# A change to a kernel

A Trainium2 kernel in raw Bass. Each change is traced through the code before it is run; then its result is given, and at the end why.

## The inputs

From the reference program:

~~~python
D_MODEL = 1024
BATCH = 1
SEQ = 512
DEPTH = 2
DEC_BATCH = 1
DEC_SEQ = 256
PAST_LEN = 128
N_META = 16
BLOCK = 128
WINDOW = 128
N_HEADS = 8
N_KV_HEADS = 2
GQA_GROUP = N_HEADS // N_KV_HEADS
HEAD_DIM = 64
Q_DIM = N_HEADS * HEAD_DIM
KV_DIM = N_KV_HEADS * HEAD_DIM
POOL_DIM = D_MODEL // 2
POOL_WINDOWS = (2, 4, 8, 16)
N_POOL_GROUPS = len(POOL_WINDOWS)
POOL_GROUP = POOL_DIM // N_POOL_GROUPS
IN_DIM = Q_DIM + 2 * KV_DIM + POOL_DIM
MIX_DIM = Q_DIM + POOL_DIM
N_FOURIER_GROUPS = 4
FOURIER_GROUP = D_MODEL // N_FOURIER_GROUPS
D_FF = 2816
N_EVEN = (DEPTH + 1) // 2
N_ODD = DEPTH // 2
EPS = 1e-6
NEG_INF = -1e30
kernel_name = "hybrid_bidir_swa_pool_fnet_encoder"
_drawn_inputs = setup_inputs
def setup_inputs(seed: int = 0) -> dict:
    key = jax.random.key(seed)
    ks = jax.random.split(key, 20)
    f32 = jnp.float32
    def nrm(k, shape, scale):
        return jax.random.normal(k, shape, f32) * scale
    def gain(k, shape):
        return 1.0 + 0.02 * jax.random.normal(k, shape, f32)
    return {
        "x_prompt": nrm(ks[0], (BATCH, SEQ, D_MODEL), 1.0),
        "x_sample": nrm(ks[1], (DEC_BATCH, DEC_SEQ, D_MODEL), 1.0),
        "meta_tokens": nrm(ks[2], (N_META, D_MODEL), 1.0),
        "norm_ffn1": gain(ks[3], (DEPTH, D_MODEL)),
        "ffn1_w_gate": nrm(ks[4], (DEPTH, D_MODEL, D_FF), D_MODEL ** -0.5),
        "ffn1_w_up": nrm(ks[5], (DEPTH, D_MODEL, D_FF), D_MODEL ** -0.5),
        "ffn1_w_down": nrm(ks[6], (DEPTH, D_FF, D_MODEL), D_FF ** -0.5),
        "norm_mix": gain(ks[7], (DEPTH, D_MODEL)),
        "w_in_ap": nrm(ks[8], (N_EVEN, D_MODEL, IN_DIM), D_MODEL ** -0.5),
        "attn_sink": nrm(ks[9], (N_EVEN, N_HEADS), 0.5),
        "pool_w": nrm(ks[10], (N_EVEN, N_POOL_GROUPS, POOL_GROUP, POOL_GROUP), POOL_GROUP ** -0.5),
        "pool_scale": gain(ks[11], (N_EVEN, POOL_DIM)),
        "w_out_ap": nrm(ks[12], (N_EVEN, MIX_DIM, D_MODEL), MIX_DIM ** -0.5),
        "w_out_fourier": nrm(ks[13], (N_ODD, D_MODEL, D_MODEL), D_MODEL ** -0.5),
        "norm_ffn2": gain(ks[14], (DEPTH, D_MODEL)),
        "ffn2_w_gate": nrm(ks[15], (DEPTH, D_MODEL, D_FF), D_MODEL ** -0.5),
        "ffn2_w_up": nrm(ks[16], (DEPTH, D_MODEL, D_FF), D_MODEL ** -0.5),
        "ffn2_w_down": nrm(ks[17], (DEPTH, D_FF, D_MODEL), D_FF ** -0.5),
        "norm_final": gain(ks[18], (D_MODEL,)),
    }
def setup_inputs(seed=0):
    import zlib
    import numpy as np
    out = dict(_drawn_inputs(seed))
    spreads = {}
    factors = {'norm_ffn1': 5.222,
     'norm_mix': 3.657,
     'attn_sink': 60.352,
     'pool_scale': 5.024,
     'norm_ffn2': 6.078,
     'norm_final': 8.391}
    for name, (base, spread) in spreads.items():
        noise = np.random.default_rng([zlib.crc32(name.encode()), seed]).standard_normal(out[name].shape)
        drawn = base * np.exp(spread * noise) if base else spread * noise
        out[name] = __import__('jax').numpy.asarray(drawn.astype(out[name].dtype))
    for name, factor in factors.items():
        out[name] = (out[name] * factor).astype(out[name].dtype)
    return out
~~~

## The kernel

This version passes the check below. Parts that the changes do not touch are left out, as marked.

~~~python
from contextlib import ExitStack
from dataclasses import dataclass
import numpy as np
import concourse.bass as bass
from concourse import mybir
from concourse.alu_op_type import AluOpType as ALU
P = 128
D_MODEL, D_FF, N_META = 1024, 2816, 16
L_PROMPT, L_SAMPLE = 512 + N_META, 256 + N_META
SEQS = ((0, L_PROMPT), (L_PROMPT, L_SAMPLE))
T = L_PROMPT + L_SAMPLE
TH = T // 2
KD = D_MODEL // P
KP = KD // 2
FF_TILES = D_FF // P
EPS = 1e-6
N_HEADS, HEAD_DIM, WINDOW = 8, 64, 128
POOL_WINDOWS = (2, 4, 8, 16)
NEG_INF = -1e30
PAD = 8
POOL_AT = (PAD, PAD + L_PROMPT + 2 * PAD)
POOL_W = T + 4 * PAD
ATT_TILES = [(s0, L, t, min(P, L - t)) for s0, L in SEQS for t in range(0, L, P)]
SCORES = 8
KEYS = 3 * P
FT = [(106, [0, 106, 212, 318, L_PROMPT - 106]), (92, [0, 92, L_SAMPLE - 92])]
FT_TILES = [(SEQS[s][0] + t, FT[s][0], s) for s in range(2) for t in FT[s][1]]
FOLD = [L // 2 + 2 for _, L in SEQS]
NF = sum(FOLD)
GROUP = 256
DCOL = GROUP + 2
MX = 66
NORMS = ("ffn1_0", "mix_0", "ffn2_0", "ffn1_1", "mix_1", "ffn2_1", "final")
NORM_FFN = {"ffn1_0": 0, "ffn2_0": 1, "ffn1_1": 2, "ffn2_1": 3}
N_FFN = 4
S0 = L_PROMPT
FFN_TOKENS = (
# ... lines 38 to 42 left out
FFN_COLS = [sum(n for _, n in bank_runs[0]) for bank_runs in FFN_TOKENS]
CHUNKS = (5, 5, 6, 6)
CHUNK_AT = (0, 5, 10, 16)
CMAX = max(CHUNKS)
CHUNK_OF = [c for c, n in enumerate(CHUNKS) for _ in range(n)]
PRODUCTS = ("P1", "P5", "P6", "P3", "P7", "P2", "P4")
WEIGHT_OF = ("A11", "S1", "S2", "S4", "S3", "A12", "A22")
FORM_OF = ("B11", "T1", "T2", "B22", "T3", "B21", "N4")
FORM_AT = {"N4": 0, "B11": 1, "T1": 2, "T2": 3, "B22": 4, "T3": 5, "B21": 6}
QUARTER = KP * P
QUARTER_AT = {"A11": 0, "A21": QUARTER, "A12": 2 * QUARTER, "A22": 3 * QUARTER}
NS = 6
SUM_AHEAD, HI_AHEAD, LO_AHEAD = 5, 4, 3
RAW_COLS = 4 * QUARTER
N_IN = 10
N_TABLE = 4
FK = 9
# ... lines 60 to 65 left out
W_UNITS = []
LOADS = []
LAST_UNIT = {}
GU = [[0] * FF_TILES for _ in range(N_FFN)]
DN = [[[0] * KD for _ in CHUNKS] for _ in range(N_FFN)]
WIN, WOUT, WF = [], [], []
# ... lines 72 to 88 left out
def parts_of(n):
    return (3, n - 3)
def plan_square(name, first_units, blocks):
    for r in range(blocks):
        first_units.append(len(W_UNITS))
        for half in range(2):
            W_UNITS.append(Unit("raw", len(LOADS), (r % 2) * 2 * QUARTER + half * QUARTER, QUARTER))
        if r % 2:
            LOADS.append(((name, r // 2), RAW_COLS))
            LAST_UNIT[len(LOADS) - 1] = len(W_UNITS) - 1
# ... lines 99 to 103 left out
TABLE_LOAD = len(LOADS)
# ... lines 105 to 114 left out
N_UNITS = len(W_UNITS)
N_LOADS = len(LOADS)
SUM_AT, FOLD_AT = {}, {}
for _n, _u in enumerate(W_UNITS):
    if _u.kind[0] == "S":
        SUM_AT[_n] = len(SUM_AT) + 1
    elif _u.kind in ("even", "odd"):
        FOLD_AT[_n] = len(FOLD_AT) + 1
FULL_AT = [16 * (n // 2 + 1) for n in range(N_LOADS)]
LATE = (1, 3)
ADD_AT, HI_AT, LO_AT = {}, {}, {}
# ... lines 126 to 143 left out
LAST_IN_CHUNK = [j + 1 == FF_TILES or CHUNK_OF[j + 1] != CHUNK_OF[j] for j in range(FF_TILES)]
# ... lines 145 to 149 left out
def build(nc, x, gains, sinks, ident_in, alibi_in, edges_in, pool_w_in, tables, gate_up, down5, down6,
          w_in, w_out, w_fourier, y):
    f32, f32r = mybir.dt.float32, mybir.dt.float32r
    ACT = mybir.ActivationFunctionType
    ctx = ExitStack()
    def sb(name, shape, dt=f32):
        return ctx.enter_context(nc.sbuf_tensor(name, shape, dt))
    def scope(tensors):
        own = ExitStack()
        out = [own.enter_context(nc.sbuf_tensor(name, shape, dt)) for name, shape, dt in tensors]
        own.close()
        return out
    def sem(name):
        return ctx.enter_context(nc.semaphore(name))
    def as32(ap):
        return ap.bitcast(f32)
# ... lines 166 to 176 left out
    (w_lo, xf_hi, xf_lo, act_hi, act_lo, g0, g1, up, p5) = scope([
        ("w_lo", [P, NS, QUARTER], f32r),
        ("xf_hi", [P, 7, KP, TH], f32r), ("xf_lo", [P, 7, KP, TH], f32r),
        ("act_hi", [P, CMAX, T], f32r), ("act_lo", [P, CMAX, T], f32r),
        ("g0", [P, T], f32), ("g1", [P, T], f32), ("up", [P, T], f32), ("p5", [P, TH], f32)])
    gate = (g0, g1)
    (w_sum, _, xf32, _, act32, square, sum_sq, diag, b12) = scope([
        ("w_sum", [P, NS, QUARTER], f32),
        ("xf_hi_", [P, 7, KP, TH], f32), ("xf32", [P, 7, KP, TH], f32),
        ("act_hi_", [P, CMAX, T], f32), ("act32", [P, CMAX, T], f32),
        ("square", [P, T], f32), ("sum_sq", [P, T], f32), ("diag", [P, KD * 100], f32),
        ("b12", [P, TH], f32)])
# ... lines 189 to 199 left out
    CS = 2 * (5 * FOLD[0] + 3 * FOLD[1])
# ... lines 201 to 210 left out
    banks = ctx.enter_context(nc.psum_tensor("banks", [P, 8, 512], f32))
    AUX, STAT = 4, 6
    SUM53, OWN2 = 2, 3
    def slot(s, cols=TH):
        return banks[:, 2 * s:2 * s + 2, 0:cols]
    def two(ap):
        return ap.rearrange("p (b t) -> p b t", b=2)
# ... lines 218 to 220 left out
    raw_full = [sem(f"raw_full{s}") for s in range(2)]
    sum_made = sem("sum_made")
    fold_done = sem("fold_done")
    w_hi_done = sem("w_hi_done")
    w_ready = sem("w_ready")
    table_hi = sem("table_hi")
    table_done = sem("table_done")
    unit_done = sem("unit_done")
# ... lines 229 to 261 left out
    def norm_of(stage):
        return NORMS.index(stage)
    BCAST_NORMS = [0, 1, 2, 3, 5, 6]
    PLAIN = [norm_of("mix_0"), norm_of("mix_1")]
    def wait_table(engine, r):
        engine.wait_ge(raw_full[(TABLE_LOAD + r) % 2], FULL_AT[TABLE_LOAD + r])
    def raw_cols(u):
        return raw[u.load % 2][:, u.at:u.at + u.cols]
    def quarter(u, name):
        return raw[u.load % 2][:, QUARTER_AT[name]:QUARTER_AT[name] + QUARTER]
    def token_parts(f):
        out = []
        for half, bank_runs in enumerate(FFN_TOKENS[f]):
            c = 0
            for t, n in bank_runs:
                out.append((half, c, t, n))
                c += n
        return out
    @block.sync
    def _(sp):
        def source(what):
            if what[0] == "gate_up":
                return gate_up[what[1], what[2]]
            if what[0] == "down":
                _, f, c, i = what
                return down5[f, c, i] if c < 2 else down6[f, c - 2, i]
            return {"w_in": w_in, "w_out": w_out, "tables": tables, "w_fourier": w_fourier}[what[0]][what[1]]
        for n, (what, cols) in enumerate(LOADS):
            if n >= 2:
                before = n - 2
                if TABLE_LOAD <= before < TABLE_LOAD + N_TABLE:
                    sp.wait_ge(table_done, before - TABLE_LOAD + 1)
                else:
                    sp.wait_ge(w_ready, LAST_UNIT[before] + 1)
            sp.dma_start(raw[n % 2][:, 0:cols], source(what)).then_inc(raw_full[n % 2], 16)
            if what == ("w_in", 2):
                sp.wait_ge(unit_done, WIN[0])
                for dst, src in ((alibi, alibi_in), (edges, edges_in), (pool_w, pool_w_in)):
                    sp.dma_start(dst[:].rearrange("p a b -> p (a b)") if len(dst.shape) == 3 else
                                 dst[:].rearrange("p a b c d -> p (a b c d)"), src[:, :]).then_inc(mix_in, 16)
        for k in range(KD):
            sp.wait_ge(y_done, k + 1)
            sp.dma_start(y[:, k * T:(k + 1) * T], h[:, k, :]).then_inc(y_out, 16)
        sp.wait_ge(y_out, 16 * KD)
# ... lines 306 to 336 left out
    CD_ORDER = [("cd", 0), ("cd", 1), ("pd", 0), ("cd", 2), ("pd", 1), ("cd", 3), ("pd", 2),
                ("pd", 3), ("px", 4)]
    TABLE_COLS = {1: (0, 4 * FOLD[0]), 2: (4 * FOLD[0], 8 * FOLD[0]),
                  3: (8 * FOLD[0], 10 * FOLD[0] + 6 * FOLD[1])}
    FIRST_CD = (0, 1, 2, 3, 4, 5, 7)
    def cd_bank(cd):
        return FIRST_CD[cd] if cd < len(FIRST_CD) else cd % 4
    def cs_at(tile, part):
        if tile < 5:
            return (2 * tile + part) * FOLD[0]
        return 10 * FOLD[0] + (2 * (tile - 5) + part) * FOLD[1]
    UNITS = [(i, hd) for i in range(len(ATT_TILES)) for hd in range(N_HEADS)]
    def keys_of(i):
        s0, L, t, rows = ATT_TILES[i]
        return max(0, t - P), min(L, t + 2 * P)
    @block.gpsimd
    def _(pool):
        nc.gpsimd.memset(ones[:, :], 1.0).then_inc(setup_done, 1)
        nc.gpsimd.memset(minus_half[:, :], -0.5).then_inc(setup_done, 1)
        pool.wait_ge(setup_done, 2)
        def power(i):
            pool.wait_ge(var_done, i + 1)
            if i == norm_of("mix_1"):
                for s, (rows, at) in enumerate(FT):
                    c = slice(0, 5) if s == 0 else slice(5, 8)
                    last = nc.gpsimd.tensor_tensor(rstd_tok[0:rows, c], var[0:rows, c],
                                                   minus_half[0:rows, c], ALU.pow)
            else:
                last = nc.gpsimd.tensor_tensor(rstd_tok[0:100, :], var[0:100, :],
                                               minus_half[0:100, :], ALU.pow)
            last.then_inc(rstd_tok_done, 1)
        chain = [0]
        def then(ins):
            chain[0] += 1
            ins.then_inc(pool_chain, 1)
            pool.wait_ge(pool_chain, chain[0])
        power(norm_of("ffn1_0"))
        pool.wait_ge(unit_done, WIN[0])
        for a, b in ((0, PAD), (PAD + L_PROMPT, POOL_AT[1]), (POOL_AT[1] + L_SAMPLE, POOL_W)):
            nc.gpsimd.memset(u_pad[:, :, a:b], 0.0).then_inc(pad_done, 1)
        power(norm_of("mix_0"))
        pool.wait_ge(mix_in, 48)
        for g, w in enumerate(POOL_WINDOWS):
            pool.wait_ge(pad_done, 3)
            pool.wait_ge(in_evac, g + 1)
            u = u_pad[:, g, :]
            lo, hi = 1, POOL_W
            then(nc.gpsimd.tensor_tensor(pool_a[:, lo:hi], u[:, lo - 1:hi - 1], u[:, lo:hi], ALU.add))
            src, dst, size = pool_a, pool_b, 2
            while size < w:
                q = size // 2
                then(nc.gpsimd.tensor_tensor(dst[:, lo + q:hi - q], src[:, lo:hi - 2 * q],
                                             src[:, lo + 2 * q:hi], ALU.add))
                lo, hi, size = lo + q, hi - q, 2 * size
                src, dst = dst, src
            ends = (POOL_AT[0] + L_PROMPT - PAD, POOL_AT[1] + L_SAMPLE - PAD)
            for side, (a, b) in enumerate((POOL_AT, ends)):
                part = src[:, a:b + PAD].rearrange("p c -> p c")
                for s, at in enumerate((a, b)):
                    last = nc.gpsimd.tensor_tensor(src[:, at:at + PAD], src[:, at:at + PAD],
                                                   edges[:, g, s, side, :], ALU.mult)
                    if not (side and s):
                        last.then_inc(pool_chain, 1)
                        chain[0] += 1
            then(last)
            a, b = POOL_AT[0], POOL_AT[1] + L_SAMPLE
            then(nc.gpsimd.tensor_scalar(dst[:, a:b], src[:, a:b], 1.0 / w, None, ALU.mult))
            nc.gpsimd.tensor_tensor(u[:, a:b], dst[:, a:b], u[:, a:b], ALU.subtract)\
                .then_inc(pooled_done, 1)
            pool.wait_ge(pooled_done, g + 1)
        power(norm_of("ffn2_0"))
        power(norm_of("ffn1_1"))
        pool.wait_ge(unit_done, WF[0])
        nc.gpsimd.memset(as32(yx_hi[:, :, :]), 0.0).then_inc(yx_zero, 1)
        nc.gpsimd.memset(as32(yx_lo[:, :, :]), 0.0).then_inc(yx_zero, 1)
        power(norm_of("mix_1"))
        pool.wait_ge(yx_zero, 2)
        def fold(m):
            for n in (WF[m], WF[m] + 2):
                u = W_UNITS[n]
                pool.wait_ge(raw_full[u.load % 2], FULL_AT[u.load])
                pool.wait_ge(unit_done, n - NS + 1)
                a, b = raw[u.load % 2][:, 0:4 * P], raw[u.load % 2][:, 4 * P:8 * P]
                if u.kind == "even":
                    nc.gpsimd.tensor_tensor(w_sum[:, n % NS, :], a, b, ALU.add).then_inc(fold_done, 1)
                else:
                    nc.gpsimd.tensor_tensor(w_sum[:, n % NS, :], b, a, ALU.subtract).then_inc(fold_done, 1)
        cd = 0
        for kind, g in CD_ORDER:
            if kind == "cd":
                cd += 1
                pool.wait_ge(cd_done, 8 * cd)
                for (dst, src) in ((yx_hi, y_hi), (yx_lo, y_lo)):
                    for s, (rows, _) in enumerate(FT):
                        c = slice(0, 5) if s == 0 else slice(5, 8)
                        last = nc.gpsimd.tensor_copy(dst[0:rows, c, g:g + 1],
                                                     src[0:rows, g % 2, c, GROUP:GROUP + 1])
                        last.then_inc(yx_done, 1)
        for m in (0, 1):
            fold(m)
        for m in range(KD):
            if 1 <= m < KD - 1:
                fold(m + 1)
            pool.wait_ge(odd_done, m + 1)
            half = L_PROMPT // 2 + 1
            fwd, bwd = h[:, m, 0:half], h[:, m, half:L_PROMPT]
            nc.gpsimd.tensor_tensor(fwd, fwd, odd[:, 0:half], ALU.add).then_inc(odd_added, 1)
            nc.gpsimd.tensor_tensor(bwd, bwd, odd[:, half - 2:0:-1], ALU.subtract)\
                .then_inc(odd_added, 1)
        power(norm_of("ffn2_1"))
        power(norm_of("final"))
    @block.scalar
    def _(act):
        A = nc.scalar
        made = [0]
        def weight_hi(n):
            u = W_UNITS[n]
            if u.kind in ("even", "odd"):
                act.wait_ge(fold_done, FOLD_AT[n])
                source = w_sum[:, n % NS, 0:u.cols]
            elif u.kind[0] == "S":
                act.wait_ge(sum_made, SUM_AT[n])
                source = w_sum[:, n % NS, 0:u.cols]
            else:
                act.wait_ge(raw_full[u.load % 2], FULL_AT[u.load])
                source = raw_cols(u)
            if n >= NS:
                act.wait_ge(unit_done, n - NS + 1)
            A.activation(w_hi[:, n % NS, 0:u.cols], source, ACT.Copy).then_inc(w_hi_done, 1)
        def weights_to(k, limit=N_UNITS):
            while made[0] <= min(k + HI_AHEAD, limit - 1):
                weight_hi(made[0])
                made[0] += 1
        def table_part(r):
            wait_table(act, r)
            source = raw[(TABLE_LOAD + r) % 2]
            if r == 0:
                act.wait_ge(act_ready, 3 * FF_TILES)
                A.activation(dft_hi[:, :, :], source[:, 0:2 * DCOL].rearrange("p (a b) -> p a b", a=2),
                             ACT.Copy).then_inc(table_hi, 1)
            else:
                act.wait_ge(unit_done, WF[0])
                a, b = TABLE_COLS[r]
                rows = FT[0][0]
                A.activation(cs_hi[0:rows, a:b], source[0:rows, 0:b - a], ACT.Copy).then_inc(table_hi, 1)
        def squares(i, m):
            if m == 0:
                if i:
                    act.wait_ge(stat_done, i)
                A.activation(sum_sq[:, :], h[:, m, :], ACT.Square).then_inc(sq_done, 1)
            else:
                if 7 * i + m > 1:
                    act.wait_ge(sum_done, 7 * i + m - 1)
                A.activation(square[:, :], h[:, m, :], ACT.Square).then_inc(sq_done, 1)
        def plain_hi(i, m):
            A.activation(xn_hi[:, m, :], h[:, m, :], ACT.Copy,
                         scale=gain[:, i * KD + m:i * KD + m + 1]).then_inc(xn_hi_done, 1)
        def gained_tile(f, m):
# ... lines 495 to 497 left out
            for half, c, t, n in token_parts(f):
# ... lines 499 to 504 left out
                last = A.activation(out, h[:, m, t:t + n], ACT.Copy,
                                    scale=gain[:, i * KD + m:i * KD + m + 1])
            last.then_inc(gained, 1)
        def form_high(f, form, k):
            C = FFN_COLS[f]
            if form[0] == "B":
                act.wait_ge(gained, f * KD + 2 * k + (1 if form == "B11" else 2))
            else:
                act.wait_ge(form_added, ADD_AT[f, form, k])
            A.activation(xf_hi[:, FORM_AT[form], k, 0:C], xf32[:, FORM_AT[form], k, 0:C], ACT.Copy)\
                .then_inc(form_hi, 1)
        def form_high_all(f, form):
            C = FFN_COLS[f]
            if form[0] == "B":
                act.wait_ge(gained, (f + 1) * KD)
            else:
                act.wait_ge(form_added, ADD_AT[f, form, KP - 1])
            A.activation(xf_hi[:, FORM_AT[form], :, 0:C], xf32[:, FORM_AT[form], :, 0:C], ACT.Copy)\
                .then_inc(form_hi, 1)
        def norm_tile(i, m, next_unit=None):
            if NORMS[i] in NORM_FFN:
                f, k = NORM_FFN[NORMS[i]], m // 2
                if m % 2 == 0:
                    squares(i, m)
                    gained_tile(f, m)
                    form_high(f, "B11", k)
                else:
                    gained_tile(f, m)
                    form_high(f, "T1", k)
                    squares(i, m)
                    for form in ("T2", "B22", "T3", "B21", "N4"):
                        form_high(f, form, k)
                        if next_unit is not None and form in ("T2", "T3"):
                            next_unit += 1
                            weights_to(next_unit)
            else:
                if i != norm_of("final"):
                    plain_hi(i, m)
                squares(i, m)
        def gate_silu(J, cols):
            A.activation(gate[J % 2][:, cols], gate[J % 2][:, cols], ACT.Silu)
        def ffn(f, norm_after):
            C = FFN_COLS[f]
            W = 2 * C
            for c, n_tiles in enumerate(CHUNKS):
                for j in range(CHUNK_AT[c], CHUNK_AT[c] + n_tiles):
# ... lines 551 to 553 left out
                    weights_to(n0)
                    act.wait_ge(unit_done, n0 + 1)
                    if J >= 2:
                        act.wait_ge(prod_done, J - 1)
# ... lines 558 to 564 left out
                    weights_to(n0 + 1)
                    act.wait_ge(unit_done, n0 + 2)
                    if J:
                        act.wait_ge(up2_done, J)
# ... lines 569 to 571 left out
                    weights_to(n0 + 2)
                    act.wait_ge(unit_done, n0 + 3)
                    A.activation(g[:, C:W], banks[:, acc, 0:C], ACT.Copy).then_inc(copied, 1)
                    if not first:
# ... lines 576 to 579 left out
                    weights_to(n0 + 4)
                    act.wait_ge(unit_done, n0 + 5)
                    if J:
                        act.wait_ge(prod_done, J)
                    if j == 0:
                        act.wait_ge(bcast_done, BCAST_NORMS.index(
                            norm_of(("ffn1_0", "ffn2_0", "ffn1_1", "ffn2_1")[f])) + 1)
                    A.activation(up[:, C:W], banks[:, acc, 0:C], ACT.Copy).then_inc(copied, 1)
# ... lines 588 to 600 left out
                D = (f * len(CHUNKS) + c) * KD
# ... lines 602 to 666 left out
        def out_hi(i):
            s0, L, t, rows = ATT_TILES[i]
            act.wait_ge(quad_out, 2 * i + 2)
            A.activation(xn_hi[:, 0:4, s0 + t:s0 + t + rows],
                         banks[:, 5 + i % 3, :].rearrange("p (k r) -> p k r", k=4)[:, :, 0:rows],
                         ACT.Copy).then_inc(mix_hi_done, 1)
        NQ = len(ATT_TILES) * 2
# ... lines 674 to 687 left out
        for m in range(KD):
# ... lines 689 to 692 left out
            gained_tile(1, m)
        act.wait_ge(unit_done, WOUT[KD - 1] + 2)
        for n, form in enumerate(FORM_OF):
            form_high_all(1, form)
# ... lines 697 to 704 left out
        for kind, g in CD_ORDER:
# ... lines 706 to 726 left out
        for m in range(KD):
            act.wait_ge(unit_done, WF[m] + 3)
            if m:
                act.wait_ge(odd_added, 2 * m)
                act.wait_ge(odd_sample, m)
            A.activation(odd[:, :], banks[:, 2 * (m % 2) + 1, 0:NF], ACT.Copy).then_inc(odd_done, 1)
            weights_to(WF[m] + 4 if m < KD - 2 else WF[m] + 3)
            act.wait_ge(four_added, m + 1)
            squares(norm_of("ffn2_1"), m)
            gained_tile(3, m)
        for n, form in enumerate(FORM_OF):
            form_high_all(3, form)
            if n < 3:
                weights_to(GU[3][0] + n)
        ffn(3, norm_of("final"))
    @block.vector
    def _(dve):
        V = nc.vector
        summed, made = [0], [0]
        def weight_sum(n):
            u, out = W_UNITS[n], w_sum[:, n % NS, :]
            if n >= NS:
                dve.wait_ge(unit_done, n - NS + 1)
            dve.wait_ge(raw_full[u.load % 2], FULL_AT[u.load])
            if u.kind == "S1":
                ins = V.tensor_tensor(out, quarter(u, "A21"), quarter(u, "A22"), ALU.add)
            elif u.kind == "S2":
                dve.wait_ge(sum_made, SUM_AT[n - 1])
                ins = V.tensor_tensor(out, w_sum[:, (n - 1) % NS, :], quarter(u, "A11"), ALU.subtract)
            elif u.kind == "S4":
                dve.wait_ge(sum_made, SUM_AT[n - 1])
                ins = V.tensor_tensor(out, quarter(u, "A12"), w_sum[:, (n - 1) % NS, :], ALU.subtract)
            else:
                ins = V.tensor_tensor(out, quarter(u, "A11"), quarter(u, "A21"), ALU.subtract)
            ins.then_inc(sum_made, 1)
        def weight_lo(n):
            u = W_UNITS[n]
            dve.wait_ge(w_hi_done, n + 1)
            source = raw_cols(u) if u.kind in ("raw", "A11", "A12", "A22") else w_sum[:, n % NS, 0:u.cols]
            V.tensor_tensor(w_lo[:, n % NS, 0:u.cols], source, as32(w_hi[:, n % NS, 0:u.cols]),
                            ALU.subtract).then_inc(w_ready, 1)
        def weights_to(k, limit=N_UNITS):
            while made[0] <= min(k + LO_AHEAD, limit - 1):
                while summed[0] <= min(made[0] - LO_AHEAD + SUM_AHEAD, limit - 1):
                    if W_UNITS[summed[0]].kind[0] == "S":
                        weight_sum(summed[0])
                    summed[0] += 1
                weight_lo(made[0])
                made[0] += 1
        def first_sums():
            for n in range(SUM_AHEAD - LO_AHEAD):
                if W_UNITS[n].kind[0] == "S":
                    weight_sum(n)
                summed[0] += 1
        def table_part(r):
            dve.wait_ge(table_hi, r + 1)
            source = raw[(TABLE_LOAD + r) % 2]
            if r == 0:
                V.tensor_tensor(dft_lo[:, :, :], source[:, 0:2 * DCOL].rearrange("p (a b) -> p a b", a=2),
                                as32(dft_hi[:, :, :]), ALU.subtract).then_inc(table_done, 1)
            else:
                a, b = TABLE_COLS[r]
                rows = FT[0][0]
                V.tensor_tensor(cs_lo[0:rows, a:b], source[0:rows, 0:b - a],
                                as32(cs_hi[0:rows, a:b]), ALU.subtract).then_inc(table_done, 1)
        def add_square(i, m):
            if m:
                dve.wait_ge(sq_done, i * KD + m + 1)
                if m > 1:
                    dve.wait_ge(sum_done, 7 * i + m - 1)
                V.tensor_tensor(sum_sq[:, :], sum_sq[:, :], square[:, :], ALU.add).then_inc(sum_done, 1)
        def plain_lo(i, m):
            dve.wait_ge(xn_hi_done, PLAIN.index(i) * KD + m + 1)
            V.scalar_tensor_tensor(xn_lo[:, m, :], h[:, m, :], gain[:, i * KD + m:i * KD + m + 1],
                                   as32(xn_hi[:, m, :]), ALU.mult, ALU.subtract).then_inc(xn_ready, 1)
        def form(f, name, k):
            return xf32[:, FORM_AT[name], k, 0:FFN_COLS[f]]
        def form_sum(f, name, k):
            C = FFN_COLS[f]
# ... lines 806 to 818 left out
        def form_low(f, name, k):
            dve.wait_ge(form_hi, HI_AT[f, name, k])
            C = FFN_COLS[f]
            V.tensor_tensor(xf_lo[:, FORM_AT[name], k, 0:C], form(f, name, k),
                            as32(xf_hi[:, FORM_AT[name], k, 0:C]), ALU.subtract).then_inc(form_ready, 1)
        def late_forms(f, last_unit):
            C = FFN_COLS[f]
            dve.wait_ge(unit_done, last_unit + 1)
            dve.wait_ge(form_added, ADD_AT[f, "T3", KP - 1])
            V.tensor_tensor(xf32[:, FORM_AT["N4"], :, 0:C], xf32[:, FORM_AT["B21"], :, 0:C],
                            xf32[:, FORM_AT["T2"], :, 0:C], ALU.subtract).then_inc(form_added, 1)
            dve.wait_ge(form_added, ADD_AT[f, "N4", 0])
            for n, name in enumerate(FORM_OF):
                dve.wait_ge(form_hi, HI_AT[f, name, 0])
                V.tensor_tensor(xf_lo[:, FORM_AT[name], :, 0:C], xf32[:, FORM_AT[name], :, 0:C],
                                as32(xf_hi[:, FORM_AT[name], :, 0:C]), ALU.subtract).then_inc(form_ready, 1)
                if n < 3:
                    weights_to(last_unit + 1 + n)
        def norm_tile(i, m, next_unit=None):
            if NORMS[i] in NORM_FFN:
                f, k = NORM_FFN[NORMS[i]], m // 2
                if m % 2 == 0:
                    add_square(i, m)
                    form_sum(f, "T1", k)
                    form_low(f, "B11", k)
                else:
                    form_sum(f, "T2", k)
                    form_sum(f, "T3", k)
                    form_sum(f, "N4", k)
                    dve.wait_ge(form_added, ADD_AT[f, "N4", k])
                    form_low(f, "T1", k)
                    add_square(i, m)
                    for name in ("T2", "B22", "T3", "B21", "N4"):
                        form_low(f, name, k)
                        if next_unit is not None and name in ("T2", "T3"):
                            next_unit += 1
                            weights_to(next_unit)
            else:
                if i != norm_of("final"):
                    plain_lo(i, m)
                add_square(i, m)
        def variance(i):
            dve.wait_ge(stat_done, i + 1)
            if i == norm_of("mix_1"):
                for s, (rows, at) in enumerate(FT):
                    c = slice(0, 5) if s == 0 else slice(5, 8)
                    last = V.tensor_scalar(var[0:rows, c], banks[0:rows, STAT, c], 1.0 / D_MODEL,
                                           EPS, ALU.mult, ALU.add)
            else:
                last = V.tensor_scalar(var[0:100, :], banks[0:100, STAT, 0:KD], 1.0 / D_MODEL, EPS,
                                       ALU.mult, ALU.add)
            last.then_inc(var_done, 1)
        def diagonal(i):
            dve.wait_ge(rstd_tok_done, i + 1)
            V.tensor_tensor(diag[0:100, :].rearrange("p (k t) -> p k t", k=KD),
                            ident[0:100, None, 0:100].to_broadcast([100, KD, 100]),
                            rstd_tok[0:100, :, None].to_broadcast([100, KD, 100]),
                            ALU.mult).then_inc(diag_done, 1)
        def spread(i):
            b = BCAST_NORMS.index(i) + 1
            dve.wait_ge(bcast_done, b)
            cols = FFN_COLS[NORM_FFN[NORMS[i]]] if NORMS[i] in NORM_FFN else TH
            V.tensor_copy(two(rstd[:, 0:2 * cols]), banks[:, AUX:AUX + 2, 0:cols])\
                .then_inc(rstd_done, 1)
            dve.wait_ge(rstd_done, b)
        def add_to_h(f, m):
            if len(FFN_TOKENS[f][1]) == 1:
                return V.scalar_tensor_tensor(two(h[:, m, :]), slot(2 + m % 2), 0.5, two(h[:, m, :]),
                                              ALU.mult, ALU.add)
            parts = token_parts(f)
            if f == 0:
                parts.append((0, 0, S0, N_META))
            for half, c, t, n in parts:
                last = V.scalar_tensor_tensor(h[:, m, t:t + n], banks[:, 4 + 2 * (m % 2) + half, c:c + n],
                                              0.5, h[:, m, t:t + n], ALU.mult, ALU.add)
            return last
        def ffn(f, norm_before, norm_after):
            C = FFN_COLS[f]
            W = 2 * C
            r1, r2 = rstd[:, 0:C], rstd[:, C:W]
            def up_first(j, J):
                dve.wait_ge(unit_done, GU[f][j] + 7)
                V.tensor_tensor(up[:, 0:C], banks[:, j % 2, 0:C], r1, ALU.mult).then_inc(up1_done, 1)
            def up_second(J):
                dve.wait_ge(copied, 4 * J + 4)
                V.tensor_tensor(up[:, C:W], up[:, C:W], p5[:, 0:C], ALU.add).then_inc(up2_done, 1)
                dve.wait_ge(up2_done, J + 1)
                V.tensor_tensor(up[:, C:W], up[:, C:W], r2, ALU.mult).then_inc(up2_scaled, 1)
            def product(j, J):
                dve.wait_ge(silu_done, J + 1)
                dve.wait_ge(up1_done, J + 1)
                dve.wait_ge(up2_scaled, J + 1)
                V.tensor_tensor(act32[:, j - CHUNK_AT[CHUNK_OF[j]], 0:W], up[:, 0:W], gate[j % 2][:, 0:W],
                                ALU.mult).then_inc(prod_done, 1)
            def act_low(j, J):
                t = j - CHUNK_AT[CHUNK_OF[j]]
                dve.wait_ge(act_hi_done, J + 1)
                V.tensor_tensor(act_lo[:, t, 0:W], act32[:, t, 0:W], as32(act_hi[:, t, 0:W]),
                                ALU.subtract).then_inc(act_ready, 1)
            for c, n_tiles in enumerate(CHUNKS):
                for j in range(CHUNK_AT[c], CHUNK_AT[c] + n_tiles):
# ... lines 920 to 939 left out
                    weights_to(n0 + 3)
                    dve.wait_ge(unit_done, n0 + 4)
                    dve.wait_ge(copied, 4 * J + 3)
                    V.tensor_tensor(g[:, C:W], banks[:, SUM53, 0:C], g[:, C:W], ALU.add).then_inc(g2_done, 1)
                    weights_to(n0 + 4)
                    if j == 0:
# ... lines 946 to 950 left out
                    weights_to(n0 + 5)
                    dve.wait_ge(unit_done, n0 + 6)
                    V.tensor_tensor(g[:, 0:C], banks[:, OWN2, 0:C], g[:, 0:C], ALU.add).then_inc(g1_done, 1)
                    if last:
                        dve.wait_ge(g1_done, J + 1)
# ... lines 956 to 964 left out
                for m in range(KD):
                    n = DN[f][c][m]
                    weights_to(n, limit)
                    if m:
                        dve.wait_ge(unit_done, DN[f][c][m - 1] + 2)
                        add_to_h(f, m - 1).then_inc(down_added, 1)
                        if final:
                            norm_tile(norm_after, m - 1)
                    weights_to(n + 1, limit)
                n = DN[f][c][KD - 1] + 2
                if final and f == 2:
                    table_part(0)
                else:
                    weights_to(n)
                dve.wait_ge(unit_done, n)
                add_to_h(f, KD - 1).then_inc(down_added, 1)
                if final:
                    norm_tile(norm_after, KD - 1, n if f == 1 else None)
                    variance(norm_after)
        dve.wait_ge(const_in, 48)
        first_sums()
        for m in range(KD):
            dve.wait_ge(h_in[m], 16)
            norm_tile(0, m)
            if m % 2:
                weights_to(m // 2 - 3)
        variance(0)
        ffn(0, norm_of("ffn1_0"), norm_of("mix_0"))
        diagonal(norm_of("mix_0"))
        spread(norm_of("mix_0"))
        for r in range(N_IN):
            s = r % 2
            dve.wait_ge(unit_done, WIN[r] + 2)
            if r < 4:
                cut = L_PROMPT - TH
                V.tensor_tensor(u_pad[:, r, PAD:PAD + TH], banks[:, 2 * s, 0:TH], rstd[:, 0:TH],
# ... lines 1001 to 1016 left out
        def score_quad(q):
# ... lines 1018 to 1042 left out
            V.tensor_tensor(sink_d[0:rows, q % 2, :], sink[0:rows, hb:hb + 4],
                            neg_max[0:rows, q % 2, :], ALU.add).then_inc(sinkd_done, 1)
        def norm_quad(q):
            i = q // 2
# ... lines 1047 to 1050 left out
            V.tensor_tensor(rden[0:rows, q % 2, :], row_sum[0:rows, q % 2, :],
                            sink_e[0:rows, q % 2, :], ALU.add).then_inc(den_done, 1)
            dve.wait_ge(den_done, q + 1)
            V.reciprocal(rden[0:rows, q % 2, :], rden[0:rows, q % 2, :]).then_inc(rden_done, 1)
# ... lines 1055 to 1059 left out
        def tile_lo(i):
            s0, L, t, rows = ATT_TILES[i]
            dve.wait_ge(mix_hi_done, i + 1)
            V.tensor_tensor(xn_lo[:, 0:4, s0 + t:s0 + t + rows],
                            banks[:, 5 + i % 3, :].rearrange("p (k r) -> p k r", k=4)[:, :, 0:rows],
                            as32(xn_hi[:, 0:4, s0 + t:s0 + t + rows]),
                            ALU.subtract).then_inc(mix_ready, 1)
        NQ = len(ATT_TILES) * 2
        for q in range(NQ):
# ... lines 1069 to 1080 left out
        for m in range(KD):
            dve.wait_ge(unit_done, WOUT[m] + 2)
            V.tensor_tensor(two(h[:, m, :]), slot(m % 2), two(h[:, m, :]), ALU.add)\
                .then_inc(out_added, 1)
# ... lines 1085 to 1100 left out
        for kind, g in CD_ORDER:
            if kind == "cd":
                for i, (t0, rows, s) in enumerate(FT_TILES):
                    dve.wait_ge(cd_hi, cd + 1)
                    V.scalar_tensor_tensor(y_lo[0:rows, g % 2, i, :], banks[0:rows, cd_bank(cd), 0:DCOL],
                                           rstd_tok[0:rows, i:i + 1], as32(y_hi[0:rows, g % 2, i, :]),
                                           ALU.mult, ALU.subtract).then_inc(cd_done, 1)
                    cd += 1
                if g == 0:
# ... lines 1110 to 1117 left out
            else:
                dve.wait_ge(pd_hi, pd + 1)
                V.tensor_tensor(px_lo[0:MX, :], banks[0:MX, 4 + pd % 4, 0:NF],
                                as32(px_hi[0:MX, :]), ALU.subtract).then_inc(pd_done, 1)
        weights_to(WF[0] + 2)
        for m in range(KD):
# ... lines 1124 to 1134 left out
            for s, (s0, L) in enumerate(SEQS):
# ... lines 1136 to 1140 left out
                c0 += FOLD[s]
            last.then_inc(four_added, 1)
            if m < KD - 2:
                weights_to(WF[m] + 5)
# ... lines 1145 to 1162 left out
    def _(pe):
        M = nc.tensor
        def triple(out, lhs, rhs, first, last):
            (a_hi, a_lo), (b_hi, b_lo) = lhs, rhs
            for j, (a, b) in enumerate(((a_hi, b_hi), (a_hi, b_lo), (a_lo, b_hi))):
                ins = M.matmul(out, a, b, start=first and j == 0, stop=last and j == 2)
            return ins
        def token_halves(bank, lhs, rhs_hi, rhs_lo, cols, first, last):
            for j, (a, b) in enumerate(((lhs[0], rhs_hi), (lhs[0], rhs_lo), (lhs[1], rhs_hi))):
                for half in range(2):
                    ins = M.matmul(banks[:, bank + half, 0:cols], a,
                                   b[:, half * cols:(half + 1) * cols],
                                   start=first and j == 0, stop=last and j == 2)
            return ins
        def weights(n, k, rows=P):
            s = n % NS
            return w_hi[0:rows, s, k * P:(k + 1) * P], w_lo[0:rows, s, k * P:(k + 1) * P]
        def square_block(n, bank, before=None):
            for kt in range(KD):
                if kt % KP == 0:
                    pe.wait_ge(w_ready, n + kt // KP + 1)
                if before:
                    before(kt)
                ins = token_halves(bank, weights(n + kt // KP, kt % KP), xn_hi[:, kt, :], xn_lo[:, kt, :],
                                   TH, kt == 0, kt == KD - 1)
                if kt % KP == KP - 1:
                    ins.then_inc(unit_done, 1)
        def statistics(i):
            pe.wait_ge(sum_done, 7 * i + 7)
            pe.wait_ge(setup_done, 2)
            tiles = [(100 * k, 100) for k in range(KD)]
            if i == norm_of("mix_1"):
                tiles = [(t0, rows) for t0, rows, _ in FT_TILES]
            for k, (t0, rows) in enumerate(tiles):
                ins = M.matmul(banks[0:rows, STAT, k:k + 1], sum_sq[:, t0:t0 + rows], ones[:, 0:1],
                               start=True, stop=True)
            ins.then_inc(stat_done, 1)
        def broadcast(i):
            pe.wait_ge(diag_done, BCAST_NORMS.index(i) + 1)
            halves = FFN_TOKENS[NORM_FFN.get(NORMS[i], 1)]
            for half, bank_runs in enumerate(halves):
                c = 0
                for t, n in bank_runs:
                    ins = M.matmul(banks[:, AUX + half, c:c + n], ones[0:100, :],
                                   diag[0:100, t:t + n], start=True, stop=True)
                    c += n
            ins.then_inc(bcast_done, 1)
        def ffn(f, norm_before):
            C = FFN_COLS[f]
            def product(j, q):
# ... lines 1213 to 1235 left out
                for k in range(KP):
# ... lines 1237 to 1242 left out
                    ins = M.matmul(out, a_lo, b_hi, start=False, stop=k == KP - 1, skip_group_check=True)
                ins.then_inc(unit_done, 1)
            for c, n_tiles in enumerate(CHUNKS):
                for j in range(CHUNK_AT[c], CHUNK_AT[c] + n_tiles):
# ... lines 1247 to 1252 left out
                for m in range(KD):
                    D = (f * len(CHUNKS) + c) * KD + m
# ... lines 1255 to 1257 left out
                    for part, n_part in enumerate(parts_of(n_tiles)):
                        n = DN[f][c][m] + part
                        pe.wait_ge(w_ready, n + 1)
                        for k in range(n_part):
                            if m == 0:
                                pe.wait_ge(act_ready, f * FF_TILES + CHUNK_AT[c] + t + 1)
                            ins = token_halves(4 + 2 * (m % 2), weights(n, k), act_hi[:, t, :],
                                               act_lo[:, t, :], C, t == 0, t == n_tiles - 1)
# ... lines 1266 to 1281 left out
        def scores(u):
            i, hd = UNITS[u]
            s0, L, t, rows = ATT_TILES[i]
            k0, k1 = keys_of(i)
            side = 64 * (hd // 4)
            if u >= 3:
                pe.wait_ge(score_done, u - 2)
            M.matmul(banks[0:rows, u % 3, 0:k1 - k0],
                     q_sb[side:side + 64, hd % 4, s0 + t:s0 + t + rows],
                     k_sb[side:side + 64, s0 + k0:s0 + k1], start=True, stop=True)\
                .then_inc(score_ps, 1)
# ... lines 1293 to 1323 left out
        TCOUNT = [0]
# ... lines 1325 to 1327 left out
        NU = len(UNITS)
        AHEAD = 8
# ... lines 1330 to 1365 left out
        for kind, g in CD_ORDER:
# ... lines 1367 to 1433 left out
def alibi_table():
    r = np.arange(P)[:, None]
    j = np.arange(KEYS)[None, :] - P
    dist = np.abs(j - r)
    slopes = np.exp2(-8.0 * np.arange(1, N_HEADS + 1) / N_HEADS)
    table = np.where(dist[:, None, :] <= WINDOW, -slopes[None, :, None] * dist[:, None, :], NEG_INF)
    return table.astype(np.float32).reshape(P, N_HEADS * KEYS)
def edge_table():
    out = np.ones((4, 2, 2, PAD))
    for g, w in enumerate(POOL_WINDOWS):
        for s, (_, L) in enumerate(SEQS):
            t = np.arange(L)
            count = np.clip(t + w - w // 2, 0, L) - np.clip(t - w // 2, 0, L)
            out[g, s, 0], out[g, s, 1] = w / count[:PAD], w / count[-PAD:]
    return np.ascontiguousarray(np.broadcast_to(out.astype(np.float32).reshape(1, -1), (P, 4 * 4 * PAD)))
def dft_tables():
# ... lines 1450 to 1458 left out
    for s, (rows, starts) in enumerate(FT):
        L = SEQS[s][1]
# ... lines 1461 to 1477 left out
def kernel(**inputs):
# ... lines 1479 to 1481 left out
    def columns(w, kt):
        lead = w.shape[:-2]
        w = w.reshape(*lead, kt, P, w.shape[-1] // P, P)
        n = len(lead)
        w = w.transpose(*range(n), n + 2, n + 1, n, n + 3)
        return w.reshape(*lead, w.shape[n], P, kt * P)
# ... lines 1488 to 1493 left out
    def pairs(blocks):
        n, _, cols = blocks.shape
        return blocks.reshape(n // 2, 2, P, cols).transpose(0, 2, 1, 3).reshape(n // 2, P, 2 * cols)
# ... lines 1497 to 1527 left out
    for name, value in arrays.items():
        value = np.ascontiguousarray(value)
        launched[name + "_dram"] = value
        args.append(nc.dram_tensor(name + "_dram", value.shape, mybir.dt.from_np(value.dtype),
                                   kind="ExternalInput").ap())
    args.append(nc.dram_tensor("y_dram", (P, KD * T), mybir.dt.float32, kind="ExternalOutput").ap())
# ... lines 1534 to 1539 left out
~~~

## The check

Each version is built for the chip and then run in the instruction-level simulator with its race detector on. The run must end, and the outputs must be finite and agree with the reference within bounds. A version can fail by a data race, a semaphore race, a deadlock, NaN or inf, wrong values, a read of memory that it has not written, or a refusal by the build. The simulator fills memory that was never written with NaN and refuses most reads of bytes that still belong to an earlier tile.

## Change 1, to the kernel above

~~~diff
--- before.py
+++ after.py
@@ -370,7 +370,30 @@
             chain[0] += 1
             ins.then_inc(pool_chain, 1)
             pool.wait_ge(pool_chain, chain[0])
+        def weight_sum(n):
+            u, out = W_UNITS[n], w_sum[:, n % NS, :]
+            if n >= NS:
+                pool.wait_ge(unit_done, n - NS + 1)
+            pool.wait_ge(raw_full[u.load % 2], FULL_AT[u.load])
+            if u.kind == "S1":
+                ins = nc.gpsimd.tensor_tensor(out, quarter(u, "A21"), quarter(u, "A22"), ALU.add)
+            elif u.kind == "S2":
+                pool.wait_ge(sum_made, SUM_AT[n - 1])
+                ins = nc.gpsimd.tensor_tensor(out, w_sum[:, (n - 1) % NS, :], quarter(u, "A11"), ALU.subtract)
+            elif u.kind == "S4":
+                pool.wait_ge(sum_made, SUM_AT[n - 1])
+                ins = nc.gpsimd.tensor_tensor(out, quarter(u, "A12"), w_sum[:, (n - 1) % NS, :], ALU.subtract)
+            else:
+                ins = nc.gpsimd.tensor_tensor(out, quarter(u, "A11"), quarter(u, "A21"), ALU.subtract)
+            ins.then_inc(sum_made, 1)
+        def pair_sums(f, first, last):
+            for j in range(first, last):
+                for q, kind in enumerate(WEIGHT_OF):
+                    if kind[0] == "S":
+                        weight_sum(GU[f][j] + q)
+        pair_sums(0, 0, 1)
         power(norm_of("ffn1_0"))
+        pair_sums(0, 1, FF_TILES)
         pool.wait_ge(unit_done, WIN[0])
         for a, b in ((0, PAD), (PAD + L_PROMPT, POOL_AT[1]), (POOL_AT[1] + L_SAMPLE, POOL_W)):
             nc.gpsimd.memset(u_pad[:, :, a:b], 0.0).then_inc(pad_done, 1)
@@ -404,8 +427,12 @@
             nc.gpsimd.tensor_tensor(u[:, a:b], dst[:, a:b], u[:, a:b], ALU.subtract)\
                 .then_inc(pooled_done, 1)
             pool.wait_ge(pooled_done, g + 1)
+        pair_sums(1, 0, 1)
         power(norm_of("ffn2_0"))
+        pair_sums(1, 1, FF_TILES)
+        pair_sums(2, 0, 1)
         power(norm_of("ffn1_1"))
+        pair_sums(2, 1, FF_TILES)
         pool.wait_ge(unit_done, WF[0])
         nc.gpsimd.memset(as32(yx_hi[:, :, :]), 0.0).then_inc(yx_zero, 1)
         nc.gpsimd.memset(as32(yx_lo[:, :, :]), 0.0).then_inc(yx_zero, 1)
@@ -443,7 +470,9 @@
             nc.gpsimd.tensor_tensor(fwd, fwd, odd[:, 0:half], ALU.add).then_inc(odd_added, 1)
             nc.gpsimd.tensor_tensor(bwd, bwd, odd[:, half - 2:0:-1], ALU.subtract)\
                 .then_inc(odd_added, 1)
+        pair_sums(3, 0, 1)
         power(norm_of("ffn2_1"))
+        pair_sums(3, 1, FF_TILES)
         power(norm_of("final"))
     @block.scalar
     def _(act):
@@ -742,23 +771,7 @@
     @block.vector
     def _(dve):
         V = nc.vector
-        summed, made = [0], [0]
-        def weight_sum(n):
-            u, out = W_UNITS[n], w_sum[:, n % NS, :]
-            if n >= NS:
-                dve.wait_ge(unit_done, n - NS + 1)
-            dve.wait_ge(raw_full[u.load % 2], FULL_AT[u.load])
-            if u.kind == "S1":
-                ins = V.tensor_tensor(out, quarter(u, "A21"), quarter(u, "A22"), ALU.add)
-            elif u.kind == "S2":
-                dve.wait_ge(sum_made, SUM_AT[n - 1])
-                ins = V.tensor_tensor(out, w_sum[:, (n - 1) % NS, :], quarter(u, "A11"), ALU.subtract)
-            elif u.kind == "S4":
-                dve.wait_ge(sum_made, SUM_AT[n - 1])
-                ins = V.tensor_tensor(out, quarter(u, "A12"), w_sum[:, (n - 1) % NS, :], ALU.subtract)
-            else:
-                ins = V.tensor_tensor(out, quarter(u, "A11"), quarter(u, "A21"), ALU.subtract)
-            ins.then_inc(sum_made, 1)
+        made = [0]
         def weight_lo(n):
             u = W_UNITS[n]
             dve.wait_ge(w_hi_done, n + 1)
@@ -767,17 +780,8 @@
                             ALU.subtract).then_inc(w_ready, 1)
         def weights_to(k, limit=N_UNITS):
             while made[0] <= min(k + LO_AHEAD, limit - 1):
-                while summed[0] <= min(made[0] - LO_AHEAD + SUM_AHEAD, limit - 1):
-                    if W_UNITS[summed[0]].kind[0] == "S":
-                        weight_sum(summed[0])
-                    summed[0] += 1
                 weight_lo(made[0])
                 made[0] += 1
-        def first_sums():
-            for n in range(SUM_AHEAD - LO_AHEAD):
-                if W_UNITS[n].kind[0] == "S":
-                    weight_sum(n)
-                summed[0] += 1
         def table_part(r):
             dve.wait_ge(table_hi, r + 1)
             source = raw[(TABLE_LOAD + r) % 2]
@@ -982,7 +986,6 @@
                     norm_tile(norm_after, KD - 1, n if f == 1 else None)
                     variance(norm_after)
         dve.wait_ge(const_in, 48)
-        first_sums()
         for m in range(KD):
             dve.wait_ge(h_in[m], 16)
             norm_tile(0, m)
~~~

### Trace

1. Hunks in order.
 - Pool gains `weight_sum`: it reads `raw` quarters and `w_sum` slot `(n - 1) % NS`, writes `w_sum` slot `n % NS`, waits `unit_done`, `raw_full`, `sum_made`, and increments `sum_made`.
 - Pool gains `pair_sums(f, first, last)`. Calls for f=0 sit around `power(norm_of("ffn1_0"))`.
 - Calls for f=1 and f=2 sit around `power` of ffn2_0 and ffn1_1.
 - Calls for f=3 come after the Fourier loop, around `power` of ffn2_1.
 - DVE loses `weight_sum` and `summed`.
 - DVE `weights_to` loses the inner loop that made sums ahead of `weight_lo`.
 - DVE loses `first_sums` and its call.

2. Operands. `WEIGHT_OF` is A11, S1, S2, S4, S3, A12, A22, so q = 1..4 per tile are sums. Each is a GpSimd `tensor_tensor` with SBUF operands of `[P, QUARTER]` = 128 x 512, using add or subtract. No PSUM operand appears, so the Trainium skill's rule that GpSimd cannot reach PSUM is not touched. `quarter` is defined before the blocks, so the names resolve.

3. Counts of `sum_made`. `SUM_AT` numbers sums in unit order. Pool issues f = 0, 1, 2, 3 with ascending j and q, and nobody else increments `sum_made`. S2 and S4 wait for `SUM_AT[n - 1]` before reading the slot, which also covers the skill's warning that consecutive Pool instructions do not order the cores. S1 and S3 carry no such wait, but they read only `raw` quarters, and the same engine produces every increment in order. The count closes.

4. Does a `raw` buffer get refilled under a Pool read? The load waits `sp.wait_ge(w_ready, LAST_UNIT[before] + 1)`. `w_ready` comes from `weight_lo`, which waits `w_hi_done, n + 1`. `weight_hi` of an S unit waits `sum_made, SUM_AT[n]`. Every sum of that load thus completes before the refill. This closes.

5. Does a new sum overwrite a slot PE still reads? n = 8 goes to slot 2 and waits `unit_done` 3, so unit 2 has been consumed. A middle trip behaves likewise: n waits n-5, so unit n-6 is finished. This closes.

6. What memory is `w_sum`? The first `scope([...])` allocates `w_lo` as its first tensor, `[P, NS, QUARTER]`, and then `own.close()` frees it. The second `scope` begins with `w_sum`, same shape and 4-byte size, at the same point of the allocator. The placeholders `xf_hi_` and `act_hi_` in that list show that the second list is laid over the first on purpose. Slot s of `w_sum` is therefore slot s of `w_lo`: 512 x 4 = 2048 bytes per partition. `weight_lo` for an S unit reads `w_sum[:, n % NS, 0:u.cols]`, subtracts `w_hi`, and writes `w_lo[:, n % NS, ...]` over the same bytes.

7. Question: can `weight_lo(n - 1)` destroy the sum that S2 or S4 still needs? S2 at n reads `w_sum[:, (n - 1) % NS, :]`, and S4 reads the S2 slot. In the old `weights_to`, sums ran to `made[0] - LO_AHEAD + SUM_AHEAD`, which is made+2, before `weight_lo(made[0])`. For made = 1, sums 1, 2 and 3 preceded lo(1) on DVE's strict FIFO. The removed block carried that order along with the work.

8. New order, first tile. Pool issues S1 (n=1, slot 1), whose increment takes `sum_made` to 1. ACT's hi(1) needs only `sum_made` >= 1 and raises `w_hi_done` to 2. DVE's lo(1) needs `w_hi_done` >= 2 and writes slot 1. Pool's S2 (n=2) needs `raw_full` and `sum_made` >= 1, then reads slot 1. Both follow S1, and neither names the other: `weight_lo` has no wait on `sum_made`, and Pool has none on `w_ready`.

9. Can another chain order them by accident? Only an ACT increment placed after hi(n) and waited on by DVE before lo(n-1) would carry S2's completion. In the start loop DVE makes lo(1) at m=3 (`weights_to(-2)`) after waiting for `form_hi` values. ACT's start calls are left out, so the first tile may or may not be shielded this way.

10. Middle tile J, with n0 its first unit and n0+7 the next tile's first. DVE's `weights_to(n0 + 5)` reaches lo(n0+8), the next S1. The `copied` waits before it on DVE reach 4J+3 in a middle tile; 4J+4, through `up_second`, comes later. ACT raises 4J+4 after `weights_to(n0 + 4)`, which reaches hi(n0+8) = that same S1. hi(n0+9), which would wait on S2, comes later in ACT's stream as far as the printed lines show. Lines 946 to 950 and 588 to 600 are left out, but no printed line makes lo(n0+8) wait for the sum at n0+9. S2's own waits on `unit_done` n0+4 and `raw_full` allow it to lag S1. A DVE write and a Pool read of the same 2 KiB per partition are unordered. If lo wins, S2 becomes S1's low residue minus A11.

11. Question: does the moved position of the f=3 sums also block? Pool passes `pool.wait_ge(odd_done, m + 1)` with m=7, i.e. 8, before `pair_sums(3, 0, 1)`. ACT at m=6 calls `weights_to(WF[m] + 3)`, reaching hi(WF[6]+7). `WF[m]`, a middle unit and `WF[m] + 2` look like three units for nine blocks (`FK = 9`), with ACT reading after `unit_done` WF[m]+3. If GU[3][0] = WF[7]+3, that last hi is GU[3][0]+1, an S1. ACT would then wait for a sum that Pool makes only after ACT's m=7 `odd_done`: a cycle. The unit plan (lines 105 to 114) is left out, so this rests on inferred spacing. It lies late in the kernel.

12. Earlier `power` positions: sums for j=0 of f=0 are n=1..4 < NS and need no `unit_done`. f=2 needs only q 1..4 before `power` of ffn1_1, and ACT's lookahead there adds no later sum. These do not block.

13. Ranking. The unordered overwrite of `w_sum` by the aliased `w_lo` is met in the first feed-forward block, on nearly every tile. The probable cycle of step 11 comes only near the end. The forecast is that the race detector reports DVE's `weight_lo` against Pool's S2 or S4 read first.

Verdict before the run: it fails with a data race (chance of passing: 4 in 100).

### Result

The version failed with a data race.

~~~text
RaceCondition: Single-core race (core 0)
WRITE(w_lo) without proper synchronization with prior op READ(w_sum) which is Pool instruction #9, but this WRITE is only synchronized with Pool instructions through #8.
Prior Instruction I-426 :  PL TensorTensor wait:S[sum_made]>=1 out=[dt.float32@w_sum_set+1024:[[3072, 128], [1, 512]]] in=[dt.float32@w_sum_set+512:[[3072, 128], [1, 512]], dt.float32@raw0_set:[[2048, 128], [1, 512]]] op=AluOpType.subtract  update:S[sum_made]++1
Current Instruction I-6926 : DVE TensorTensor wait:S[w_hi_done]>=2 out=[dt.float32r@w_lo_set+512:[[3072, 128], [1, 512]]] in=[dt.float32@w_sum_set+512:[[3072, 128], [1, 512]], dt.float32@w_hi_set+512:[[3072, 128], [1, 512]]] op=AluOpType.subtract  update:S[w_ready]++1
~~~

## Trying a fix

Step 8 found this: Pool #9, I-426, is S2 reading slot 1 (`w_sum_set+512`); DVE I-6926, `weight_lo(1)`, overwrites it at `w_lo_set+512` after `w_hi_done>=2` only. S2 under S4 needs the same wait. Step 11's likely cycle is mended too.

~~~diff
--- before.py
+++ after.py
@@ -465,4 +465,6 @@
             if 1 <= m < KD - 1:
                 fold(m + 1)
+            if m == KD - 1:
+                pair_sums(3, 0, 1)
             pool.wait_ge(odd_done, m + 1)
             half = L_PROMPT // 2 + 1
@@ -471,5 +473,4 @@
             nc.gpsimd.tensor_tensor(bwd, bwd, odd[:, half - 2:0:-1], ALU.subtract)\
                 .then_inc(odd_added, 1)
-        pair_sums(3, 0, 1)
         power(norm_of("ffn2_1"))
         pair_sums(3, 1, FF_TILES)
@@ -776,4 +777,6 @@
             u = W_UNITS[n]
             dve.wait_ge(w_hi_done, n + 1)
+            if u.kind in ("S1", "S2"):
+                dve.wait_ge(sum_made, SUM_AT[n + 1])
             source = raw_cols(u) if u.kind in ("raw", "A11", "A12", "A22") else w_sum[:, n % NS, 0:u.cols]
             V.tensor_tensor(w_lo[:, n % NS, 0:u.cols], source, as32(w_hi[:, n % NS, 0:u.cols]),
~~~

Each overwrite now follows the sum that reads its slot. The removed DVE code made sums through made + 2 before `weight_lo(made)`; the new wait needs only made + 1, so it asks less of `unit_done`. The f = 3 sums now precede the last `odd_done` wait, which likely frees ACT. The remaining risk is a cycle through left-out PE or ACT lines near a `power` call. A pass is more likely than not. Chance of passing: 77 in 100.

The patched version passed the check.

The run confirms that the added wait orders S1 and S2 overwrites after the sums that read those slots; it was not run on a chip. This cures the race and leaves the sums on Pool. "The f = 3 sums now precede" holds for the first tile alone: `pair_sums(3, 1, FF_TILES)` still follows `power`. That move guesses at the left-out unit plan and was not tested alone.

## Why change 1 failed

One producer's count released both the reading sum and the chain to the overwrite, and two followers of one event are not ordered with each other by that event alone. The rule comes from the code and the message. Formerly DVE's queue, with its `SUM_AHEAD` loop, placed the reading sum before the overwrite, and for the pair shown S4, with its wait for S2's `sum_made` count, also came before `weight_lo(1)`. The Trainium skill's overview says engines synchronize only through semaphores, so a chip could make S2 from S1's low residue; not run.

The trace in hindsight. The forecast of a data race was right. Step 8 decided it and names the reported pair exactly.

Step 9 is false where it says "Only an ACT increment placed after hi(n)": a Pool increment issued after S2, such as `rstd_tok_done`, which `diagonal` waits for, could carry the order too. It comes after `weight_lo(1)`, so the result stands. The result settles step 9's open doubt: the first tile is not shielded.

Steps 10 and 12 leaned partly on left-out lines, step 11 on inferred unit spacing. Step 13's "on nearly every tile" rests on step 10; the message shows one pair, on the first tile. Step 11's cycle was never run by itself. The patched version makes all four sums of the first f = 3 tile before the last `odd_done` wait, so its pass neither proves nor refutes that cycle.

To carry over. When work moves off the engine that overwrites a buffer, list every read that the old queue order placed before the overwrite, aliased names included. Check that the overwrite is ordered after each reader, by its own wait or through a chain of waits, not just after the producer.
